# A change to a kernel

A Trainium2 kernel in Tile for eight cores. Each change is traced through the code before it is run; then its result is given, and at the end why.

## The inputs

From the reference program:

~~~python
D_MODEL = 1024
BATCH = 1
SEQ = 1024
DEPTH = 1
PLE_DIM = 256
D_CONF = D_MODEL // 2
D_SC = D_MODEL // 2
N_GROUPS_CONF = 8
N_GROUPS_SC = 8
CONF_KERNEL = 31
SC_KERNEL = 3
FFN_KERNEL = 3
D_FF = 2816
EPS = 1e-6
W_IN_COLS = 2 * D_CONF + 3 * D_SC + 2 * D_MODEL
GRID_W = 64
CTX_LEN = 256
D_MIX = D_MODEL
D_ATTN = D_MIX // 2
D_POOL = D_MIX - D_ATTN
MLA_HEADS = 4
QK_NOPE_DIM = 128
QK_ROPE_DIM = 64
QK_HEAD_DIM = QK_NOPE_DIM + QK_ROPE_DIM
V_HEAD_DIM = D_ATTN // MLA_HEADS
Q_LORA_RANK = 256
KV_LORA_RANK = 128
ROPE_AXIS_DIM = QK_ROPE_DIM // 2
ROPE_BASE = 10000.0
POOL_WINDOWS = (2, 4, 8, 16)
POOL_GROUPS = len(POOL_WINDOWS)
POOL_GROUP_DIM = D_POOL // POOL_GROUPS
Q_BLOCK = 128
NORM_EPS = 1e-6
OFF_CQ = 0
OFF_CKV = OFF_CQ + Q_LORA_RANK
OFF_KR = OFF_CKV + KV_LORA_RANK
OFF_GA = OFF_KR + QK_ROPE_DIM
OFF_PIN = OFF_GA + D_ATTN
OFF_GP = OFF_PIN + D_POOL
D_IN_PROJ = OFF_GP + D_POOL
_drawn_inputs = setup_float32
def setup_float32(seed=0):
    out = dict(first_inputs(seed))
    for name, value in second_inputs(seed + 1).items():
        if name != "x":
            out[name + "_2"] = value
    return out
def setup_float32(seed=0):
    import zlib
    import numpy as np
    out = dict(_drawn_inputs(seed))
    spreads = {}
    factors = {'b_gate': 8.0,
     'conv_a_b': 4.79,
     'ln_a_g': 3.21,
     'ln_a_b': 8.0,
     'conv_f_b': 6.214,
     'g_ple': 7.987,
     'ctx_2': 8.0,
     'c_ctx_2': 8.0,
     'b_mod_2': 5.488,
     'norm_g_2': 3.107,
     'q_lora_g_2': 8.0,
     'w_uq_2': 4.478,
     'kv_lora_g_2': 8.0,
     'q_norm_g_2': 8.0,
     'k_norm_g_2': 8.0,
     'pool_scale_2': 4.412}
    for name, (base, spread) in spreads.items():
        noise = np.random.default_rng([zlib.crc32(name.encode()), seed]).standard_normal(out[name].shape)
        drawn = base * np.exp(spread * noise) if base else spread * noise
        out[name] = __import__('jax').numpy.asarray(drawn.astype(out[name].dtype))
    for name, factor in factors.items():
        out[name] = (out[name] * factor).astype(out[name].dtype)
    return out
def setup_inputs():
    return {k: jnp.asarray(v).astype(jnp.bfloat16) for k, v in setup_float32(0).items()}
~~~

## The kernel

This version passes the check below. Parts that the changes do not touch are left out, as marked.

~~~python
import numpy as np
from concourse import mybir, bass
BF = mybir.dt.bfloat16
FP = mybir.dt.float32
HF = mybir.dt.float16
I32 = mybir.dt.int32
ACT = mybir.ActivationFunctionType
OP = mybir.AluOpType
AX = mybir.AxisListType
EPS = 1e-6
ALL8 = ("core_a", "core_b", "hbm")
GROUPS = [list(range(8))]
# ... lines 13 to 22 left out
def _tables():
    t = np.zeros((8, 128, 1 + 512 + 512), np.float32)
    pos = np.arange(1024)
    inv = 10000.0 ** (-np.arange(16, dtype=np.float32) / 16)
    ar = (pos // 64)[:, None].astype(np.float32) * inv
    ac = (pos % 64)[:, None].astype(np.float32) * inv
    ang = np.concatenate([ar, ar, ac, ac], -1)
    cos, sin = np.cos(ang), np.sin(ang)
    d = np.arange(128) % 64
    for c in range(8):
        t[c, :, 0] = 0.0 if c == 0 else 1.0
        rows = 128 * c + np.arange(128)
        j = np.arange(128)
        qr = (j % 8) * 128 + 16 * c + j // 8
        t[c, :, 1:129] = cos[rows][:, d].T
        t[c, :, 129:257] = sin[rows][:, d].T
        t[c, :, 257:385] = cos[qr][:, d].T
        t[c, :, 385:513] = sin[qr][:, d].T
        for g, w in enumerate((2, 4, 8, 16)):
            lo = np.clip(rows - w // 2, 0, 1024)
            hi = np.clip(rows - w // 2 + w, 0, 1024)
            t[c, :, 513 + 128 * g : 641 + 128 * g] = 1.0 / (hi - lo)
    return t
def _rot():
    m = np.zeros((128, 128), np.float16)
    for b in (0, 64):
        for h in (0, 32):
            for i in range(16):
                m[b + h + 16 + i, b + h + i] = -1.0
                m[b + h + i, b + h + 16 + i] = 1.0
    return m
def kernel(tc, ins, outs):
    nc = tc.nc
    pid = nc.partition_id()
# ... lines 57 to 67 stand in the diff
        return ap.unsqueeze(2).to_broadcast([ap.shape[0], ap.shape[1], n])
    def midb(ap, k):
        return ap.unsqueeze(1).to_broadcast([ap.shape[0], k, ap.shape[1]])
    def kview(ap, cols):
        return ap.rearrange("(k p) n -> p k n", p=128)[:, :, cols]
    def preload(name):
        S.preload_act_table_set(name)
    TANH, LNEXP, GELU = "exp_and_others", "natural_log_exp_and_others", "gelu_apprx_tanh_and_others"
    preload(TANH)
    pvs_ = {}
    for t in "ABCD":
        pvs_[t] = st([128, 128], BF, "pv" + t)
        V.memset(pvs_[t][:], 0.0)
    ones = st([128, 128], BF, "ones")
    V.memset(ones[:], 1.0)
    ident = st([128, 128], BF, "ident")
    ident16 = st([128, 128], HF, "ident16")
    G.affine_select(out=ident[:], in_=ones[:], pattern=[[1, 128]], compare_op=OP.is_equal, fill=0.0, base=0,
                    channel_multiplier=-1)
    V.tensor_copy(ident16[:], ident[:])
    ident2 = st([128, 128], BF, "ident2")
    V.tensor_scalar(ident2[:], ident[:], 2.0, None, OP.mult)
    epsc = st([128, 3], FP, "epsc")
    V.memset(epsc[:, 0:1], EPS)
    V.memset(epsc[:, 1:2], EPS * EPS)
    V.memset(epsc[:, 2:3], 192 * EPS)
    def onesc(v, name):
        t = st([128, 128], BF, name)
        V.memset(t[:], v)
        return t
    o1024, o512, o256, o128, ohalf = (onesc(v, "o%d" % i) for i, v in
                                      enumerate((1.0 / 1024, 1.0 / 512, 1.0 / 256, 1.0 / 128, 0.5)))
    omask = st([128, 2, 128], BF, "omask")
# ... lines 101 to 103 left out
    W = {}
    col = {}
    def wload(key, src, k, n):
        t = wp.tile([128, 4096], BF, name="w_" + key, tag="w")
        v = t[:, 0 : k * n].rearrange("p (k n) -> p k n", k=k)
        nc.sync.dma_start(out=v, in_=src)
        W[key] = v
    rows = {t: 0 for t in "ABCD"}
    def vec(t, key, ap):
# ... lines 113 to 115 left out
        col[key] = (t, r)
        rows[t] = r + n
        assert rows[t] <= 128, rows
    def vrow(t, key, ap):
        vec(t, key, ap.rearrange("(r c) -> r c", c=128))
    def flatw(key):
        return ins[key][0].rearrange("k (t c) -> (k t) c", c=128)
    s1g = tc.sbuf_pool(name="s1", bufs=1)
    s1 = s1g.__enter__()
    x = ins["x"][0]
    tab = st([128, 1025], FP, "tab")
    tv = tab_d[:, :, :]
    ctxr = st([32, 1024], BF, "ctxr")
    pr = st([128, 256], BF, "pr")
# ... lines 130 to 168 left out
    for key, src in (("gq", "q_norm_g_2"), ("gk", "k_norm_g_2")):
# ... lines 170 to 193 left out
    def pt(n, w, dt=FP):
        t = psp.tile([128, 512], FP, name="mm", tag="mm")
        v = t[:] if dt == FP else t[:].bitcast(dt)
        return v[:, 0 : n * w].rearrange("p (n w) -> p n w", n=n)
    def stat(w, n=1):
        t = pss.tile([128, 512], FP, name="st", tag="st")
        return t[:, 0:w] if n == 1 else t[:, 0 : n * w].rearrange("p (n w) -> p n w", n=n)
    def mm(out, pairs):
        n = len(pairs)
        for i, (a, b) in enumerate(pairs):
            T.matmul(out, a, b, start=(i == 0), stop=(i == n - 1))
    def zmm(key, mt, out, rhs, K=8):
        w = W[key]
        mm(out, [(w[:, k, mt * 128 : mt * 128 + 128], rhs(k)) for k in range(K)])
    def rsqrt(out, in_, eps, scale=None):
# ... lines 209 to 220 left out
    def lnexp(out, in_, bias):
        sh = list(out.shape)
        t = sb.tile([128, 512], FP, name="lnt", tag="lnt", bufs=2)[0 : sh[0], 0 : int(np.prod(sh[1:]))]
        if len(sh) == 3:
            t = t.rearrange("p (a b) -> p a b", a=sh[1])
        S.activation(t, in_, ACT.Ln, bias=bias)
        S.activation(out, t, ACT.Exp, scale=-0.5)
    pvT = {t: sb.tile([128, 128], FP, name="pvT" + t) for t in "ABCD"}
    def pv_ready(t):
        ps = pt(1, 128, BF)[:, 0, :]
        T.transpose(ps, pvs_[t][:], ident[:])
        V.tensor_copy(pvT[t][:], ps)
    def pcol(key, i=0, n=1):
        t, r = col[key]
        return pvT[t][:, r + i : r + i + n]
# ... lines 236 to 252 left out
        ps = pt(2, 160)
# ... lines 254 to 265 left out
        G.affine_select(out=da[:, :, ct, :], in_=bcast(pvT["B"][:, ct : ct + 121 : 4], 128),
                        pattern=[[0, 31], [1, 128]], compare_op=OP.is_equal, fill=0.0, base=0, channel_multiplier=-1)
    db = st([128, 12, 128], BF, "db")
    G.affine_select(out=db[:], in_=bcast(pcol("conv_b_w", 0, 12), 128), pattern=[[0, 12], [1, 128]],
                    compare_op=OP.is_equal, fill=0.0, base=0, channel_multiplier=-1)
# ... lines 271 to 277 left out
        ps = pt(2, 158)
# ... lines 279 to 282 left out
        ps = pt(2, 158)
# ... lines 284 to 286 left out
    ps = pt(8, 128, BF)
# ... lines 288 to 294 left out
        ps = pt(2, 130)
# ... lines 296 to 301 left out
        ps = pt(2, 128)
# ... lines 303 to 312 left out
        ps = pt(2, 130)
# ... lines 314 to 317 left out
    ps = pt(4, 128)
# ... lines 319 to 322 left out
    ps = pt(4, 128)
# ... lines 324 to 329 left out
        ps = pt(4, 128)
# ... lines 331 to 341 left out
    sq = st([128, 4, 128], BF, "sq")
# ... lines 343 to 347 left out
    rs = st([128, 128], FP, "rs_ln")
    rsqrt(rs[:], var, EPS)
    V.tensor_tensor(c[:], c[:], midb(rs[:], 4), OP.mult)
# ... lines 351 to 353 left out
    for ct in range(4):
        S.activation(ta[:, ct, :], c[:, ct, :], ACT.Tanh, scale=lng_h[:, ct : ct + 1], bias=lng_h[:, 4 + ct : 5 + ct])
        V.tensor_scalar(c[:, ct, :], c[:, ct, :], pcol("ln_a_g", ct), pcol("ln_a_b", ct), OP.mult, OP.add)
    V.scalar_tensor_tensor(as16[:], ta[:], 1.0, c[:], OP.add, OP.mult)
# ... lines 358 to 361 left out
    for g in range(2):
        es = slice(4 * g, 4 * g + 4)
        pa = pt(4, 128)
        pb = pt(4, 128)
        for i in range(4):
            zmm("bout", 4 * g + i, pb[:, i, :], lambda k: s16[:, k, :], K=4)
        V.scalar_tensor_tensor(m2[:, es, :], tgb[:, es, :], 1.0, pb, OP.add, OP.mult)
        for i in range(4):
            zmm("aout", 4 * g + i, pa[:, i, :], lambda k: as16[:, k, :], K=4)
        V.scalar_tensor_tensor(m1[:, es, :], tga[:, es, :], 1.0, pa, OP.add, OP.mult)
        V.scalar_tensor_tensor(m16[:, es, :], m1[:, es, :], 0.5, m2[:, es, :], OP.mult, OP.add)
    pv_ready("C")
    preload(LNEXP)
    cur["p"] = sb
    x1 = sb.tile([128, 8, 128], FP, name="x1", tag="x13")
    sqt = st([128, 8, 128], BF, "sqt")
# ... lines 378 to 380 left out
    ss = stat(128)
    for g in range(2):
        es = slice(4 * g, 4 * g + 4)
        ps = pt(4, 128)
        for i in range(4):
            zmm("wo%d" % g, i, ps[:, i, :], lambda k: m16[:, k, :])
        V.scalar_tensor_tensor(x1[:, es, :], ps, 0.5, xT[:, es, :], OP.mult, OP.add)
        S.activation(sqt[:, es, :], x1[:, es, :], ACT.Square)
        G.tensor_tensor(xg[:, es, :], x1[:, es, :], bcast(pcol("g_ffn", 4 * g, 4), 128), OP.mult)
        for k in range(4 * g, 4 * g + 4):
            T.matmul(ss, o1024[:], sqt[:, k, :], start=(k == 0), stop=(k == 7))
    lnexp(rsf[:], ss, epsc[:, 0:1])
    preload(GELU)
    s1g.__exit__(None, None, None)
    s2g = tc.sbuf_pool(name="s2", bufs=1, reuse_waits="tile")
    s2 = s2g.__enter__()
    cur["p"] = s2
    h2g = s2.tile([128, 2, 8, 512], HF, name="h2g", tag="big")
    with tc.collective(replica_groups=GROUPS, shared_outs=[h2g[:]], sems=2) as cx:
        for g in range(2):
            es = slice(4 * g, 4 * g + 4)
            V.tensor_tensor(h2[:, es, :], xg[:, es, :], midb(rsf[:], 4), OP.mult)
            inc = cx.remote_dma_broadcast_einops(h2g[:, g], h2[:, es, :].rearrange("p k w -> p (k w)"),
                                                 remote_sem=cx.sems[g], repeat="R p f -> S p R f")
        for g in range(2):
            cx.wait_inc(cx.sems[g], inc, acquire=[h2g[:, g]])
    dn = wp.tile([128, 4096], BF, name="w_dn", tag="w")[:, 0:3072].rearrange("p (k n) -> p k n", k=3)
    V.tensor_copy(dn[:, 0, 0:1], h2g[:, 1, 7, 0:1])
# ... lines 409 to 414 stand in the diff
        wload("pg%d" % i, kview(ins["w_ple_gate"][0], slice(512 * i, 512 * i + 512)), 8, 512)
    w2 = ins["w_in_2"][0]
    t = wp.tile([128, 4096], BF, name="w2a", tag="w")
    wq = t[:].rearrange("p (k n) -> p k n", k=8)
    nc.sync.dma_start(out=wq[:, :, 0:448], in_=kview(w2, slice(0, 448)))
    nc.sync.dma_start(out=wq[:, :, 448:512], in_=kview(w2, slice(384, 448)))
    wload("pin", kview(w2, slice(960, 1472)), 8, 512)
    t = wp.tile([128, 4096], BF, name="wsm", tag="w")
    wuq = t[:, 0:1536].rearrange("p (k n) -> p k n", k=2)
    wukv = t[:, 1536:2560]
    wpool = t[:, 2560:3072].rearrange("p (g n) -> p g n", g=4)
    rotm = t[:, 3072:3200].bitcast(HF)
    nc.sync.dma_start(out=wuq, in_=ins["w_uq_2"][0].rearrange("(k p) n -> p k n", p=128))
    nc.sync.dma_start(out=wukv, in_=ins["w_ukv_2"][0])
    nc.sync.dma_start(out=wpool, in_=ins["w_pool_2"][0].rearrange("g p n -> p g n"))
# ... lines 430 to 437 stand in the diff
    cc = pcol("c_2", 0, 16)
    S.activation(ct_[:], cc, ACT.Tanh, scale=0.5)
    V.scalar_tensor_tensor(ct_[:], ct_[:], 1.0, cc, OP.add, OP.mult)
    V.tensor_scalar(cs[:].rearrange("p k j -> p j k"), ct_[:].rearrange("p (j k) -> p j k", j=2), 0.5, None, OP.mult)
    sx = st([32, 1], FP, "sx")
    V.scalar_tensor_tensor(sqt[0:32].rearrange("p a b -> p (a b)"), ctxr[:], 1.0, ctxr[:], OP.mult, OP.mult, accum_out=sx[:])
    rc_ = st([32, 1], FP, "rc_")
    rsqrt(rc_[:], sx[:], EPS, 1.0 / 1024)
    dc = st([32, 32], HF, "dc")
    V.tensor_scalar(dc[:], ident16[0:32, 0:32], rc_[:], None, OP.mult)
    ps = pt(3, 2)
    for m in range(3):
        mm(ps[:, m, :], [(mod_w[:, k, m * 128 : m * 128 + 128], cs[:, k, :]) for k in range(8)])
    modl = st([128, 6], FP, "modl")
    V.tensor_copy(modl[:].rearrange("p (m j) -> p m j", j=2), ps)
    cx32 = st([128, 8, 32], FP, "cx32")
    ps = pt(8, 32)
    for k in range(8):
        T.matmul(ps[:, k, :], ctxr[:, k * 128 : k * 128 + 128], dc[:], start=(k == 0), stop=(k == 7))
    V.tensor_copy(cx32[:], ps)
    modg = st([128, 8, 6], FP, "modg")
# ... lines 459 to 464 stand in the diff
    ff = st([128, 3, 1024], BF, "ff")
    MW = (128, 128, 96)
    def up_mm(ps, mt, h, c, ks):
        w = MW[mt]
        for k in ks:
            T.matmul(ps[0:w, :], W["up%d" % (k // 4)][:, k % 4, h, 128 * mt : 128 * mt + w],
                     h2g[:, k // 4, 4 * c : 4 * c + 4, (k % 4) * 128 : (k % 4) * 128 + 128],
                     start=(k == 0), stop=(k == 7))
    def cfw(k, mt):
        return pcol("cfw%d" % k, mt) if mt < 2 else pcol("cfwt", k)
    def gate_copy(pg, mt, c):
        w = MW[mt]
        S.copy(gs[0:w, mt, 2 + 512 * c : 514 + 512 * c], pg[0:w, :])
    def gate_tail(pv, mt, c):
        w = MW[mt]
        o = 512 * c
        fg = s2.tile([128, 512], FP, name="fg", tag="fg", bufs=2)
        ge = s2.tile([128, 512], FP, name="ge", tag="ge", bufs=2)
        b = pcol("cfb", mt) if mt < 2 else pcol("cfb2")
        V.tensor_scalar(fg[0:w, :], gs[0:w, mt, o : o + 512], cfw(0, mt)[0:w], b[0:w], OP.mult, OP.add)
        for k in (1, 2):
            V.scalar_tensor_tensor(fg[0:w, :], gs[0:w, mt, o + k : o + k + 512], cfw(k, mt)[0:w], fg[0:w, :],
                                   OP.mult, OP.add)
        S.activation(ge[0:w, :], fg[0:w, :], ACT.Gelu_apprx_tanh)
        V.tensor_tensor(ff[0:w, mt, o : o + 512], ge[0:w, :], pv[0:w, :], OP.mult)
    def bank():
        return pt(1, 512)[:, 0, :]
# ... lines 492 to 497 left out
    for n in range(6):
        c, mt = divmod(n, 3)
        if c == 0:
            pg, pv = b0[mt]
        else:
            pg, pv = bank(), bank()
            up_mm(pg, mt, 0, 1, range(8))
            up_mm(pv, mt, 1, 1, range(8))
        gate_copy(pg, mt, c)
        if todo:
# ... lines 508 to 518 stand in the diff
                for i in range(4):
                    m = 4 * g + i
                    ps = bank()
                    for kt in range(3):
                        w = MW[kt]
                        T.matmul(ps, dn[0:w, kt, m * 128 : m * 128 + 128], ff[0:w, kt, 512 * c : 512 * c + 512],
                                 start=(kt == 0), stop=(kt == 2))
                    dst = part[g][:, 4 * c : 4 * c + 4, 128 * i : 128 * i + 128]
                    src = ps.rearrange("p (r w) -> p r w", r=4)
                    if i % 2 == 0:
                        S.copy(dst, src)
                    else:
                        V.tensor_copy(dst, src)
            inc = cx.remote_dma_broadcast_einops(red[g][:], part[g], remote_sem=cx.sems[g],
# ... lines 533 to 573 stand in the diff
    for g in range(2):
# ... lines 575 to 580 stand in the diff
        for k in range(4 * g, 4 * g + 4):
            T.matmul(ss, o1024[:], sqt[:, k, :], start=(k == 0), stop=(k == 7))
    lnexp(rsf[:], ss, epsc[:, 0:1])
    preload(TANH)
    for g in range(2):
        es = slice(4 * g, 4 * g + 4)
        V.tensor_tensor(h3[:, es, :], xg[:, es, :], midb(rsf[:], 4), OP.mult)
    x3 = sb.tile([128, 8, 128], FP, name="x3", tag="x13")
    tp = s2.tile([128, 8, 128], FP, name="tp")
    ss1, ss2 = stat(128), stat(128)
    for g in range(2):
        ps = pt(4, 128)
        es = slice(4 * g, 4 * g + 4)
        for i in range(4):
            zmm("pg%d" % g, i, ps[:, i, :], lambda k: h3[:, k, :])
        S.activation(tp[:, es, :], ps, ACT.Tanh, scale=0.5)
    preload(LNEXP)
    for g in range(2):
        es = slice(4 * g, 4 * g + 4)
        V.scalar_tensor_tensor(tp[:, es, :], tp[:, es, :], 1.0, pvs[:, es, :], OP.add, OP.mult)
        V.tensor_tensor(x3[:, es, :], x2[:, es, :], tp[:, es, :], OP.add)
        S.activation(sqt[:, es, :], x3[:, es, :], ACT.Square)
        G.tensor_tensor(xg[:, es, :], x3[:, es, :], bcast(gfs[:, es], 128), OP.mult)
    mm(ss1, [(o1024[:], sqt[:, k, :]) for k in range(8)])
    mm(ss2, [(ogf[:, k, :], sqt[:, k, :]) for k in range(8)])
# ... lines 606 to 613 stand in the diff
        V.tensor_tensor(hh[:, es, 0:128], xg[:, es, :], bcast(mod[:, es, 0], 128), OP.add)
    s2g.__exit__(None, None, None)
# ... lines 616 to 787 stand in the diff
        Sx = {}
        def scores(h):
            s = Sx[h] = pa.tile([128, 1536], FP, name="Sx", tag="S")
            kv = KVp[h // 2]
            o = 160 * (h % 2)
            for (c0, n) in ((0, 512), (512, 512), (1024, 256)):
                r = c0 // 128
                if n == 512:
                    kn_, kr_ = kv[:, r : r + 4, o : o + 128], kv[:, r : r + 4, 320:448]
                else:
                    kn_, kr_ = kv[:, :, o + 128 : o + 160], kv[:, :, 448:480]
                mm(s[:, c0 : c0 + n], [(qn[:, h, :], kn_), (qrr[:, h, :], kr_)])
        P, sm, mx = {}, {}, {}
        def rowmax(h):
            mx[h] = s3.tile([128, 1], FP, name="mx", tag="mx", bufs=3)
            V.tensor_reduce(mx[h][:], Sx[h][:, 0:1280], AX.X, OP.max, negate=True)
        def expo(h):
            P[h] = s3.tile([128, 1280], HF, name="P", tag="P", bufs=3)
            sm[h] = s3.tile([128, 1], FP, name="sm", tag="sm", bufs=3)
            S.activation(P[h][:], Sx[h][:, 0:1280], ACT.Exp, bias=mx[h][:], accum_out=sm[h][:])
        def norm(h):
            V.reciprocal(sm[h][:], sm[h][:])
            V.tensor_scalar(P[h][:], P[h][:], sm[h][:], None, OP.mult)
        def transp(h):
            PT = s3.tile([128, 10, 128], HF, name="PT", tag="PT", bufs=2)
            for g in range(2):
                pq = pa.tile([128, 512], FP, name="pq", tag="q")
                pv_ = pq[:].bitcast(HF)[:, 0:640].rearrange("p (n w) -> p n w", n=5)
                for i in range(5):
                    t = 5 * g + i
                    T.transpose(pv_[:, i, :], P[h][:, t * 128 : t * 128 + 128], ident16[:])
                if g == 0:
                    V.tensor_copy(PT[:, 0:5, :], pv_)
# ... lines 821 to 834 stand in the diff
                for n, k in enumerate(ks):
                    T.matmul(o, br[:, k, :], wog[g][:, k, :], start=(first and n == 0), stop=(last and n == len(ks) - 1))
# ... lines 837 to 874 stand in the diff
                V.tensor_copy(yr[:, 0:512], o)
            else:
                S.copy(yr[:, 512:1024], o)
        with tc.collective(replica_groups=GROUPS, shared_outs=[fin[0], fin[1]], sems=2) as cx:
            for g in range(2):
                inc = cx.remote_dma_broadcast_einops(fin[g], yr[:, 512 * g : 512 * g + 512], remote_sem=cx.sems[g],
                                                     repeat="R p f -> S p R f")
            for g in range(2):
                cx.wait_inc(cx.sems[g], inc, acquire=[fin[g]])
        for g in range(2):
# ... lines 885 to 887 stand in the diff
~~~

## The check

Each version is built for the chip and then run in the instruction-level simulator with its race detector on. The run must end, and the outputs must be finite and agree with the reference within bounds. A version can fail by a data race, a semaphore race, a deadlock, NaN or inf, wrong values, a read of memory that it has not written, or a refusal by the build. The simulator fills memory that was never written with NaN and refuses most reads of bytes that still belong to an earlier tile. Tile gives a tile its slot at its first write; tiles of one tag take their slots in the order in which the code first writes them, while other ready work may be reordered; a deadlock over slots is found when the kernel is built. The race detector takes semaphore waits and drains, with what follows from them, as order. Queue order serves between TensorE's matmuls and transposes, except in the row-tile case below; on another engine it does not order a compute instruction's write after an earlier compute instruction's read, whatever the distance. It also counts as data races, when nothing orders them, two engines on one PSUM bank and 32-partition quadrant, reads included; two matmuls from different row tiles of one tiling mode into one bank and quadrant; and two Pool instructions in which different Q7 cores both read or both write the same 16 partitions, the cores being counted from each operand's start partition. A wait on an engine's compute instruction covers its earlier compute instructions. Most reads of SBUF or PSUM bytes last written under another tensor's name are refused, padding included.

## Change 1, to the kernel above

~~~diff
--- before.py
+++ after.py
@@ -57,11 +57,13 @@
     tab_d = nc.inline_tensor(_tables(), name="tables")
     rot_d = nc.inline_tensor(_rot(), name="rotm")
     with tc.sbuf_pool(name="sb", bufs=1) as sb, tc.sbuf_pool(name="wp", bufs=11) as wp:
-        with tc.manual_schedule(engines={mybir.EngineType.Activation, mybir.EngineType.Pool}):
-            _body(tc, nc, pid, tab_d, rot_d, sb, wp, ins, outs)
+        _body(tc, nc, pid, tab_d, rot_d, sb, wp, ins, outs)
 def _body(tc, nc, pid, tab_d, rot_d, sb, wp, ins, outs):
     V, S, G, T = nc.vector, nc.scalar, nc.gpsimd, nc.tensor
     cur = {"p": sb}
+    E = mybir.EngineType
+    order = tc.manual_schedule(engines={E.Activation, E.Pool})
+    order.__enter__()
     def st(shape, dt, name):
         return cur["p"].tile(shape, dt, name=name)
     def bcast(ap, n):
@@ -409,6 +411,8 @@
     wd = ins["w_down"][0]
     nc.sync.dma_start(out=dn[:, 0:2, :], in_=wd[0:256, :].rearrange("(k p) n -> p k n", p=128))
     nc.sync.dma_start(out=dn[0:96, 2, :], in_=wd[256:352, :])
+    for i in range(2):
+        wload("out%d" % i, kview(ins["w_out_2"][0], slice(512 * i, 512 * i + 512)), 8, 512)
     wload("ple", ins["w_ple"][0].rearrange("(k p) n -> p k n", p=128), 2, 1024)
     nc.sync.dma_start(out=tab[:, 1:], in_=tv[bass.ds(pid, 1), :, 1:].rearrange("a p f -> (a p) f"))
     for i in range(2):
@@ -430,8 +434,6 @@
     nc.sync.dma_start(out=rotm, in_=rot_d[:, :])
     wload("ga", kview(w2, slice(448, 960)), 8, 512)
     wload("gp", kview(w2, slice(1472, 1984)), 8, 512)
-    for i in range(2):
-        wload("out%d" % i, kview(ins["w_out_2"][0], slice(512 * i, 512 * i + 512)), 8, 512)
     cur["p"] = sb
     ct_ = st([128, 16], FP, "ct_")
     cs = st([128, 8, 2], HF, "cs")
@@ -459,6 +461,33 @@
     with tc.collective(replica_groups=GROUPS, shared_outs=[modg[:]], sems=1) as cx:
         inc = cx.remote_dma_broadcast_einops(modg[:], modl[:], remote_sem=cx.sems[0], repeat="R p f -> S p R f")
         cx.wait_inc(cx.sems[0], inc, acquire=[modg[:]])
+    mod = sb.tile([128, 24, 2], FP, name="mod")
+    scg = sb.tile([128, 8, 2], FP, name="scg")
+    V.tensor_tensor(mod[:], modg[:].rearrange("p r (m j) -> p (r m) j", j=2), bcast(pcol("bmod", 0, 24), 2), OP.add)
+    V.scalar_tensor_tensor(scg[:], mod[:, 8:16, :], 1.0, bcast(pcol("norm_g_2", 0, 8), 2), OP.add, OP.mult)
+    cur["p"] = sb
+    hh = st([128, 8, 160], HF, "hh")
+    V.tensor_tensor(cx32[:], cx32[:], bcast(scg[:, :, 1], 32), OP.mult)
+    V.tensor_tensor(hh[:, :, 128:160], cx32[:], bcast(mod[:, 0:8, 1], 32), OP.add)
+    gfs = st([128, 8], FP, "gfs")
+    V.tensor_tensor(gfs[:], scg[:, :, 0], pcol("g_final", 0, 8), OP.mult)
+    gf2 = st([128, 8], FP, "gf2")
+    V.tensor_tensor(gf2[:], pcol("g_final", 0, 8), pcol("g_final", 0, 8), OP.mult)
+    ogf = st([128, 8, 128], HF, "ogf")
+    V.tensor_scalar(ogf[:], bcast(gf2[:], 128), 1.0 / 1024, None, OP.mult)
+    edg = st([128, 10, 64], HF, "edg")
+    qrr = st([128, 4, 128], HF, "qrr")
+    gk2 = st([128, 2], FP, "gk2")
+    V.tensor_scalar(gk2[:, 0:1], pcol("gk"), float(np.sqrt(192.0)), None, OP.mult)
+    V.tensor_scalar(gk2[:, 1:2], pcol("gk2"), float(np.sqrt(192.0)), None, OP.mult)
+    gB = st([128, 1024], HF, "gB")
+    for g in range(2):
+        ps = pt(4, 128)
+        for i in range(4):
+            dg = s2.tile([128, 128], HF, name="dg", tag="dg", bufs=2)
+            V.tensor_scalar(dg[:], ident16[:], mod[:, 16 + 4 * g + i, 0:1], None, OP.mult)
+            mm(ps[:, i, :], [(ones[:], dg[:])])
+        S.copy(gB[:, 512 * g : 512 * g + 512], ps.rearrange("p n w -> p (n w)"))
     cur["p"] = s2
     gs = st([128, 3, 1026], FP, "gs")
     V.memset(gs[:, :, 0:2], 0.0)
@@ -508,11 +537,15 @@
             gate_tail(*todo)
         todo = (pv, mt, c)
     gate_tail(*todo)
+    wog = []
+    for g in range(2):
+        w = W["out%d" % g].bitcast(HF)
+        for k in range(8):
+            G.tensor_tensor(w[:, k, :], W["out%d" % g][:, k, :], gB[:, 512 * g : 512 * g + 512], OP.mult)
+        wog.append(w)
     part_ = s2.tile([128, 2, 8, 512], HF, name="part", tag="big")
     part = [part_[:, i] for i in range(2)]
     red = [s2.tile([128, 8, 512], HF, name="red%d" % i) for i in range(2)]
-    mod = sb.tile([128, 24, 2], FP, name="mod")
-    scg = sb.tile([128, 8, 2], FP, name="scg")
     with tc.collective(replica_groups=GROUPS, shared_outs=[red[0][:], red[1][:]], sems=2) as cx:
         for g in range(2):
             for c in range(2):
@@ -533,41 +566,20 @@
                                                  rearrange="R p S f -> S p R f")
         for g in range(2):
             cx.wait_inc(cx.sems[g], inc, acquire=[red[g][:]])
-    V.tensor_tensor(mod[:], modg[:].rearrange("p r (m j) -> p (r m) j", j=2), bcast(pcol("bmod", 0, 24), 2), OP.add)
-    V.scalar_tensor_tensor(scg[:], mod[:, 8:16, :], 1.0, bcast(pcol("norm_g_2", 0, 8), 2), OP.add, OP.mult)
+    preload(LNEXP)
+    pvs = s2.tile([128, 8, 128], FP, name="pvs")
+    def ple():
+        pT = s2.tile([128, 2, 128], BF, name="pT")
+        ps = pt(2, 128, BF)
+        for k in range(2):
+            T.transpose(ps[:, k, :], pr[:, k * 128 : k * 128 + 128], ident[:])
+        S.copy(pT[:], ps)
+        for g in range(2):
+            ps = pt(4, 128)
+            for i in range(4):
+                zmm("ple", 4 * g + i, ps[:, i, :], lambda k: pT[:, k, :], K=2)
+            S.activation(pvs[:, 4 * g : 4 * g + 4, :], ps, ACT.Copy, scale=0.5)
     cur["p"] = sb
-    hh = st([128, 8, 160], HF, "hh")
-    V.tensor_tensor(cx32[:], cx32[:], bcast(scg[:, :, 1], 32), OP.mult)
-    V.tensor_tensor(hh[:, :, 128:160], cx32[:], bcast(mod[:, 0:8, 1], 32), OP.add)
-    gfs = st([128, 8], FP, "gfs")
-    V.tensor_tensor(gfs[:], scg[:, :, 0], pcol("g_final", 0, 8), OP.mult)
-    gf2 = st([128, 8], FP, "gf2")
-    V.tensor_tensor(gf2[:], pcol("g_final", 0, 8), pcol("g_final", 0, 8), OP.mult)
-    ogf = st([128, 8, 128], HF, "ogf")
-    V.tensor_scalar(ogf[:], bcast(gf2[:], 128), 1.0 / 1024, None, OP.mult)
-    gk2 = st([128, 2], FP, "gk2")
-    V.tensor_scalar(gk2[:, 0:1], pcol("gk"), float(np.sqrt(192.0)), None, OP.mult)
-    V.tensor_scalar(gk2[:, 1:2], pcol("gk2"), float(np.sqrt(192.0)), None, OP.mult)
-    gB = st([128, 1024], HF, "gB")
-    for g in range(2):
-        ps = pt(4, 128)
-        for i in range(4):
-            dg = s2.tile([128, 128], HF, name="dg", tag="dg", bufs=2)
-            V.tensor_scalar(dg[:], ident16[:], mod[:, 16 + 4 * g + i, 0:1], None, OP.mult)
-            mm(ps[:, i, :], [(ones[:], dg[:])])
-        S.copy(gB[:, 512 * g : 512 * g + 512], ps.rearrange("p n w -> p (n w)"))
-    pT = s2.tile([128, 2, 128], BF, name="pT")
-    ps = pt(2, 128, BF)
-    for k in range(2):
-        T.transpose(ps[:, k, :], pr[:, k * 128 : k * 128 + 128], ident[:])
-    S.copy(pT[:], ps)
-    pvs = s2.tile([128, 8, 128], FP, name="pvs")
-    for g in range(2):
-        ps = pt(4, 128)
-        for i in range(4):
-            zmm("ple", 4 * g + i, ps[:, i, :], lambda k: pT[:, k, :], K=2)
-        S.activation(pvs[:, 4 * g : 4 * g + 4, :], ps, ACT.Copy, scale=0.5)
-    preload(LNEXP)
     x2 = s2.tile([128, 8, 128], FP, name="x2")
     h3 = s2.tile([128, 8, 128], HF, name="h3")
     ss = stat(128)
@@ -575,6 +587,8 @@
         es = slice(4 * g, 4 * g + 4)
         ps = pt(4, 128)
         mm(ps.rearrange("p n w -> p (n w)"), [(ident16[:], red[g][:, s, :]) for s in range(8)])
+        if g == 0:
+            ple()
         V.tensor_tensor(x2[:, es, :], ps, x1[:, es, :], OP.add)
         S.activation(sqt[:, es, :], x2[:, es, :], ACT.Square)
         G.tensor_tensor(xg[:, es, :], x2[:, es, :], bcast(pcol("g_ple", 4 * g, 4), 128), OP.mult)
@@ -606,8 +620,16 @@
     e1 = st([128, 128], FP, "e1")
     S.activation(e1[:], ss1, ACT.Identity, scale=epsc[:, 0:1], bias=epsc[:, 1:2])
     V.tensor_tensor(e1[:], e1[:], ss2, OP.add)
+    rs3 = st([128, 128], FP, "rs3")
+    l3 = st([128, 128], FP, "l3")
+    S.activation(l3[:], ss1, ACT.Ln, bias=epsc[:, 0:1])
     lnexp(rsf[:], e1[:], 0.0)
-    rs3 = st([128, 128], FP, "rs3")
+    S.activation(rs3[:], l3[:], ACT.Exp, scale=-0.5)
+    pshalf = st([128, 4], FP, "pshalf")
+    V.tensor_scalar(pshalf[:], pcol("pool_scale_2", 0, 4), 0.5, None, OP.mult)
+    V.memset(qrr[:], 0.0)
+    V.memset(edg[:, 0:1, :], 0.0)
+    V.memset(edg[:, 9:10, :], 0.0)
     for g in range(2):
         es = slice(4 * g, 4 * g + 4)
         V.tensor_tensor(xg[:, es, :], xg[:, es, :], midb(rsf[:], 4), OP.mult)
@@ -616,172 +638,167 @@
     s3g = tc.sbuf_pool(name="s3", bufs=1, reuse_waits="tile")
     s3 = s3g.__enter__()
     cur["p"] = s3
-    def lat(n0, n, w, okey, gkey, out, name):
-        ps = pt(n, w)
-        for i in range(n):
-            mm(ps[:, i, :], [(wq[:, k, n0 + i * 128 : n0 + i * 128 + 128], hh[:, k, 0:w]) for k in range(8)])
-        sq = st([128, n, w], BF, name + "sq")
-        S.activation(sq[:], ps, ACT.Square)
-        rs = st([128, w], FP, name + "rs")
-        def fin():
-            ss = stat(w)
-            mm(ss, [(okey[:], sq[:, i, :]) for i in range(n)])
-            lnexp(rs[:], ss, epsc[:, 0:1])
-            for i in range(n):
-                V.scalar_tensor_tensor(out[:, i, :], ps[:, i, :], pcol(gkey, i), rs[:], OP.mult, OP.mult)
-        return fin
+    order.__exit__(None, None, None)
+    order = tc.manual_schedule(engines={E.Activation, E.Pool, E.PE, E.DVE})
+    order.__enter__()
+    def wqmm(out, n0, w):
+        mm(out, [(wq[:, k, n0 : n0 + 128], hh[:, k, 0:w]) for k in range(8)])
+    def zpin(i):
+        zmm("pin", i, upin[:, i, :], lambda k: hh[:, k, 0:128])
     ckv = st([128, 160], HF, "ckv")
     cq = st([128, 256], HF, "cq")
-    krp_g = [st([128, 480], HF, "GB%d" % g) for g in range(2)]
-    lat(256, 1, 160, o128, "kv_lora_g_2", ckv[:].unsqueeze(1), "ckv")()
+    GB = [st([128, 480], HF, "GB%d" % g) for g in range(2)]
+    cqg = st([128, 8, 256], HF, "cqg")
+    ed = st([128, 64], HF, "ed")
+    KVp = [st([128, 8, 480], HF, "KV%d" % g) for g in range(2)]
+    KVc = st([128, 8, 160], HF, "KVc")
+    ps_cq = pt(2, 128)
+    for i in range(2):
+        wqmm(ps_cq[:, i, :], 128 * i, 128)
+    sq_cq = st([128, 2, 128], BF, "sq_cq")
+    S.activation(sq_cq[:], ps_cq, ACT.Square)
+    ps_ckv = pt(1, 160)[:, 0, :]
+    wqmm(ps_ckv, 256, 160)
     krp = pt(1, 160)[:, 0, :]
-    mm(krp, [(wq[:, k, 384:512], hh[:, k, :]) for k in range(8)])
-    lat(0, 2, 128, o256, "q_lora_g_2", cq[:].rearrange("p (n w) -> p n w", n=2), "cq")()
+    wqmm(krp, 384, 160)
+    ss = stat(128)
+    mm(ss, [(o256[:], sq_cq[:, i, :]) for i in range(2)])
+    rcq = st([128, 128], FP, "rcq")
+    lnexp(rcq[:], ss, epsc[:, 0:1])
+    sq_ckv = st([128, 160], BF, "sq_ckv")
+    S.activation(sq_ckv[:], ps_ckv, ACT.Square)
+    ss = stat(160)
+    mm(ss, [(o128[:], sq_ckv[:])])
+    rckv = st([128, 160], FP, "rckv")
+    lnexp(rckv[:], ss, epsc[:, 0:1])
+    for i in range(2):
+        V.scalar_tensor_tensor(cq[:, 128 * i : 128 * i + 128], ps_cq[:, i, :], pcol("q_lora_g_2", i), rcq[:],
+                               OP.mult, OP.mult)
+    kr16 = st([128, 160], HF, "kr16")
+    V.tensor_scalar(kr16[:], krp, gk2[:, 1:2], None, OP.mult)
     krs = st([128, 160], BF, "krs")
     S.activation(krs[:], krp, ACT.Square)
-    U = st([128, 4, 144], FP, "U")
-    upin = pt(4, 128)
-    for i in range(4):
-        zmm("pin", i, upin[:, i, :], lambda k: hh[:, k, 0:128])
-    ed = st([128, 64], HF, "ed")
-    edv = ed[:].rearrange("p (g e) -> p g e", g=4)
-    V.tensor_copy(edv[:, :, 0:8], upin[:, :, 0:8])
-    V.tensor_copy(edv[:, :, 8:16], upin[:, :, 120:128])
-    edg = st([128, 10, 64], HF, "edg")
-    V.memset(edg[:, 0:1, :], 0.0)
-    V.memset(edg[:, 9:10, :], 0.0)
+    ps_rot = pt(1, 128)[:, 0, :]
+    mm(ps_rot, [(rotm, kr16[:, 0:128])])
+    krt = st([128, 128], FP, "krt")
+    V.tensor_tensor(krt[:], kr16[:, 0:128], tab[:, 1:129], OP.mult)
+    V.scalar_tensor_tensor(ckv[:], ps_ckv, pcol("kv_lora_g_2"), rckv[:], OP.mult, OP.mult)
+    krr = st([128, 160], FP, "krr")
+    V.tensor_tensor(krr[:, 0:128], ps_rot, tab[:, 129:257], OP.mult)
+    V.tensor_copy(krr[:, 128:160], kr16[:, 128:160])
+    V.tensor_tensor(krr[:, 0:128], krr[:, 0:128], krt[:], OP.add)
+    ksq = st([128, 4, 160], BF, "ksq")
     kps = []
-    ksq = st([128, 4, 160], BF, "ksq")
     for g in range(2):
         ps = pt(2, 160)
         for i in range(2):
             h = 2 * g + i
             mm(ps[:, i, :], [(wukv[:, 256 * h : 256 * h + 128], ckv[:])])
         kps.append(ps)
-    cqg = st([128, 8, 256], HF, "cqg")
-    def rope(src16, n, cos, sin, out, name):
-        ps = pt(1, n * 128)[:, 0, :]
-        mm(ps, [(rotm, src16)])
-        t1 = st([128, n, 128], FP, name + "1")
-        s3_ = src16.rearrange("p (n w) -> p n w", n=n)
-        V.tensor_tensor(t1[:], s3_, midb(cos, n), OP.mult)
-        o3 = out.rearrange("p (n w) -> p n w", n=n)
-        V.tensor_tensor(o3, ps.rearrange("p (n w) -> p n w", n=n), midb(sin, n), OP.mult)
-        V.tensor_tensor(o3, o3, t1[:], OP.add)
-    kr16 = st([128, 160], HF, "kr16")
-    V.tensor_scalar(kr16[:], krp, gk2[:, 1:2], None, OP.mult)
-    krr = st([128, 160], FP, "krr")
-    rope(kr16[:, 0:128], 1, tab[:, 1:129], tab[:, 129:257], krr[:, 0:128], "kro")
-    V.tensor_copy(krr[:, 128:160], kr16[:, 128:160])
-    KVp = [st([128, 8, 480], HF, "KV%d" % g) for g in range(2)]
-    KVc = st([128, 8, 160], HF, "KVc")
-    rk = st([128, 2, 160], FP, "rk0"), st([128, 2, 160], FP, "rk1")
-    with tc.collective(replica_groups=GROUPS, shared_outs=[cqg[:], edg[:, 1:9, :], KVp[0][:], KVp[1][:], KVc[:]], sems=5) as cx:
-        i3 = cx.remote_dma_broadcast_einops(cqg[:], cq[:], remote_sem=cx.sems[3], repeat="R p f -> S p R f")
-        i4 = cx.remote_dma_broadcast_einops(edg[:, 1:9, :], ed[:], remote_sem=cx.sems[4], repeat="R p f -> S p R f")
+        S.activation(ksq[:, 2 * g : 2 * g + 2, :], ps, ACT.Square)
+    upin = pt(4, 128)
+    rk = []
+    for g in range(2):
+        ss = stat(160, 2)
+        T.matmul(ss, ones[:], ksq[:, 2 * g : 2 * g + 2, :], start=True, stop=False)
+        T.matmul(ss, ohalf[:], midb(krs[:], 2), start=False, stop=True)
+        rk.append(st([128, 2, 160], FP, "rk%d" % g))
+        lnexp(rk[g][:], ss, epsc[:, 2:3])
+        V.scalar_tensor_tensor(GB[g][:, 0:320].rearrange("p (h w) -> p h w", h=2), kps[g], gk2[:, 0:1], rk[g][:],
+                               OP.mult, OP.mult)
+        for j in range(2):
+            sl = slice(64 * j, 64 * j + 64)
+            V.tensor_tensor(GB[g][sl, 320:480], krr[sl, :], rk[g][sl, j, :], OP.mult)
+    zpin(0)
+    zpin(1)
+    with tc.collective(replica_groups=GROUPS, shared_outs=[cqg[:], edg[:, 1:9, :], KVp[0][:], KVp[1][:], KVc[:]],
+                       sems=5) as cx:
+        def send(i, dst, src):
+            return cx.remote_dma_broadcast_einops(dst, src, remote_sem=cx.sems[i], repeat="R p f -> S p R f")
+        i0 = send(0, cqg[:], cq[:])
+        i1 = send(1, KVp[0][:], GB[0][:])
+        i1 = send(2, KVp[1][:], GB[1][:])
+        cx.wait_inc(cx.sems[0], i0, acquire=[cqg[:]])
+        cqs = st([128, 2, 16, 8], HF, "cqs")
+        for k in range(2):
+            V.tensor_copy(cqs[:, k, :, :].rearrange("p i n -> p n i"), cqg[:, :, bass.ds(pid * 16 + 128 * k, 16)])
+        cqv = cqs[:].rearrange("p k i n -> p k (i n)")
+        qn_ps = pt(4, 128)
+        qr_ps = pt(2, 128)
+        for h in range(4):
+            mm(qn_ps[:, h, :], [(wuq[:, k, 192 * h : 192 * h + 128], cqv[:, k, :]) for k in range(2)])
+        for h in range(4):
+            sl = slice(64 * (h % 2), 64 * (h % 2) + 64)
+            mm(qr_ps[sl, h // 2, :], [(wuq[:, k, 192 * h + 128 : 192 * h + 192], cqv[:, k, :]) for k in range(2)])
+        zpin(2)
+        zpin(3)
+        edv = ed[:].rearrange("p (g e) -> p g e", g=4)
+        qsq = st([128, 6, 128], BF, "qsq")
+        S.activation(qsq[:, 0:4, :], qn_ps, ACT.Square)
+        S.activation(qsq[:, 4:6, :], qr_ps, ACT.Square)
+        qr16 = st([128, 256], HF, "qr16")
+        V.tensor_scalar(qr16[:].rearrange("p (n w) -> p n w", n=2), qr_ps, pcol("gq2"), None, OP.mult)
+        V.tensor_copy(edv[:, :, 0:8], upin[:, :, 0:8])
+        V.tensor_copy(edv[:, :, 8:16], upin[:, :, 120:128])
+        i4 = send(3, edg[:, 1:9, :], ed[:])
+        i5 = send(4, KVc[:], ckv[:])
         for g in range(2):
-            S.activation(ksq[:, 2 * g : 2 * g + 2, :], kps[g], ACT.Square)
-            ss = stat(160, 2)
-            T.matmul(ss, ones[:], ksq[:, 2 * g : 2 * g + 2, :], start=True, stop=False)
-            T.matmul(ss, ohalf[:], midb(krs[:], 2), start=False, stop=True)
-            lnexp(rk[g][:], ss, epsc[:, 2:3])
-            V.scalar_tensor_tensor(krp_g[g][:, 0:320].rearrange("p (h w) -> p h w", h=2), kps[g], gk2[:, 0:1], rk[g][:],
-                                   OP.mult, OP.mult)
-            for j in range(2):
-                sl = slice(64 * j, 64 * j + 64)
-                V.tensor_tensor(krp_g[g][sl, 320:480], krr[sl, :], rk[g][sl, j, :], OP.mult)
-            i1 = cx.remote_dma_broadcast_einops(KVp[g][:], krp_g[g][:], remote_sem=cx.sems[g], repeat="R p f -> S p R f")
-        i2 = cx.remote_dma_broadcast_einops(KVc[:], ckv[:], remote_sem=cx.sems[2], repeat="R p f -> S p R f")
-        cx.wait_inc(cx.sems[3], i3, acquire=[cqg[:]])
-        cx.wait_inc(cx.sems[4], i4, acquire=[edg[:, 1:9, :]])
-        for g in range(2):
-            cx.wait_inc(cx.sems[g], i1, acquire=[KVp[g][:]])
-        cx.wait_inc(cx.sems[2], i2, acquire=[KVc[:]])
-    lnexp(rs3[:], ss1, epsc[:, 0:1])
-    S.copy(U[:, :, 8:136], upin)
-    cqs = st([128, 2, 16, 8], HF, "cqs")
-    for k in range(2):
-        V.tensor_copy(cqs[:, k, :, :].rearrange("p i n -> p n i"), cqg[:, :, bass.ds(pid * 16 + 128 * k, 16)])
-    cqv = cqs[:].rearrange("p k i n -> p k (i n)")
-    qn_ps = pt(4, 128)
-    qr_ps = pt(2, 128)
-    for h in range(4):
-        mm(qn_ps[:, h, :], [(wuq[:, k, 192 * h : 192 * h + 128], cqv[:, k, :]) for k in range(2)])
-    for h in range(4):
-        sl = slice(64 * (h % 2), 64 * (h % 2) + 64)
-        mm(qr_ps[sl, h // 2, :], [(wuq[:, k, 192 * h + 128 : 192 * h + 192], cqv[:, k, :]) for k in range(2)])
-    qsq = st([128, 6, 128], BF, "qsq")
-    S.activation(qsq[:, 0:4, :], qn_ps, ACT.Square)
-    S.activation(qsq[:, 4:6, :], qr_ps, ACT.Square)
-    qr16 = st([128, 2, 128], HF, "qr16")
-    V.tensor_scalar(qr16[:], qr_ps, pcol("gq2"), None, OP.mult)
+            cx.wait_inc(cx.sems[1 + g], i1, acquire=[KVp[g][:]])
+        cx.wait_inc(cx.sems[3], i4, acquire=[edg[:, 1:9, :]])
+        cx.wait_inc(cx.sems[4], i5, acquire=[KVc[:]])
     ss = stat(128, 4)
     T.matmul(ss.rearrange("p n w -> p (n w)"), ones[:], qsq[:, 0:4, :].rearrange("p n w -> p (n w)"), start=True, stop=False)
     for h in range(4):
         T.matmul(ss[:, h, :], omask[:, h % 2, :], qsq[:, 4 + h // 2, :], start=False, stop=(h == 3))
     rq = st([128, 4, 128], FP, "rq")
     lnexp(rq[:], ss, epsc[:, 2:3])
+    ps_rot = pt(2, 128)
+    mm(ps_rot.rearrange("p n w -> p (n w)"), [(rotm, qr16[:])])
+    qrt = st([128, 2, 128], FP, "qrt")
     qro = st([128, 2, 128], FP, "qro")
-    rope(qr16[:].rearrange("p n w -> p (n w)"), 2, tab[:, 257:385], tab[:, 385:513],
-         qro[:].rearrange("p n w -> p (n w)"), "qro")
+    V.tensor_tensor(qrt[:], qr16[:].rearrange("p (n w) -> p n w", n=2), midb(tab[:, 257:385], 2), OP.mult)
+    V.tensor_tensor(qro[:], ps_rot, midb(tab[:, 385:513], 2), OP.mult)
+    V.tensor_tensor(qro[:], qro[:], qrt[:], OP.add)
     qn = st([128, 4, 128], HF, "qn")
     V.scalar_tensor_tensor(qn[:], qn_ps, pcol("gq"), rq[:], OP.mult, OP.mult)
-    qrr = st([128, 4, 128], HF, "qrr")
-    V.memset(qrr[:], 0.0)
     for j in range(2):
         sl = slice(64 * j, 64 * j + 64)
         V.tensor_tensor(qrr[sl, j:4:2, :], qro[sl], rq[sl, j:4:2, :], OP.mult)
     preload(TANH)
+    U = st([128, 4, 144], FP, "U")
+    S.copy(U[:, :, 8:136], upin)
     sga = st([128, 4, 128], FP, "sga")
     sgp = st([128, 4, 128], FP, "sgp")
-    for key, dst in (("ga", sga), ("gp", sgp)):
-        ps = pt(4, 128)
-        for i in range(4):
-            zmm(key, i, ps[:, i, :], lambda k: hh[:, k, 0:128])
-        S.activation(dst[:], ps, ACT.Tanh, scale=0.5)
-        V.scalar_tensor_tensor(dst[:], dst[:], 1.0, ps, OP.add, OP.mult)
+    ga_ps = pt(4, 128)
+    for i in range(4):
+        zmm("ga", i, ga_ps[:, i, :], lambda k: hh[:, k, 0:128])
+    S.activation(sga[:], ga_ps, ACT.Tanh, scale=0.5)
+    V.scalar_tensor_tensor(sga[:], sga[:], 1.0, ga_ps, OP.add, OP.mult)
     x4 = h2
     G.tensor_tensor(xg[:], x3[:], bcast(pcol("g_final", 0, 8), 128), OP.mult)
     G.tensor_tensor(x4[:], xg[:], midb(rs3[:], 8), OP.mult)
     br = st([128, 8, 128], HF, "br")
-    cT = st([128, 10, 128], HF, "cT")
     ckc = st([128, 8, 32], HF, "ckc")
     G.tensor_copy(ckc[:], KVc[:, :, 128:160])
-    for g in range(2):
-        ps = pt(5, 128, HF)
-        for i in range(5):
-            t = 5 * g + i
-            if t < 8:
-                src = KVc[:, t, 0:128]
-            else:
-                src = ckc[:, 4 * (t - 8) : 4 * (t - 8) + 4, :].rearrange("p r w -> p (r w)")
-            T.transpose(ps[:, i, :], src, ident16[:])
-        V.tensor_copy(cT[:, 5 * g : 5 * g + 5, :], ps)
     eL = edg[:, bass.ds(pid, 1), :].rearrange("p a (g e) -> p (a g) e", g=4)
     eR = edg[:, bass.ds(pid + 2, 1), :].rearrange("p a (g e) -> p (a g) e", g=4)
-    V.tensor_copy(U[:, :, 0:8], eL[:, :, 8:16])
-    V.tensor_copy(U[:, :, 136:144], eR[:, :, 0:8])
+    G.tensor_copy(U[:, :, 0:8], eL[:, :, 8:16])
+    G.tensor_copy(U[:, :, 136:144], eR[:, :, 0:8])
     S1, S2, S3, S4 = (st([128, 4, 144], FP, "S%d" % i) for i in range(4))
-    V.tensor_tensor(S1[:, :, 0:143], U[:, :, 0:143], U[:, :, 1:144], OP.add)
-    V.tensor_tensor(S2[:, 1:4, 0:141], S1[:, 1:4, 0:141], S1[:, 1:4, 2:143], OP.add)
-    V.tensor_tensor(S3[:, 2:4, 0:137], S2[:, 2:4, 0:137], S2[:, 2:4, 4:141], OP.add)
-    V.tensor_tensor(S4[:, 3:4, 0:129], S3[:, 3:4, 0:129], S3[:, 3:4, 8:137], OP.add)
+    G.tensor_tensor(S1[:, :, 0:143], U[:, :, 0:143], U[:, :, 1:144], OP.add)
+    G.tensor_tensor(S2[:, 1:4, 0:141], S1[:, 1:4, 0:141], S1[:, 1:4, 2:143], OP.add)
+    G.tensor_tensor(S3[:, 2:4, 0:137], S2[:, 2:4, 0:137], S2[:, 2:4, 4:141], OP.add)
+    G.tensor_tensor(S4[:, 3:4, 0:129], S3[:, 3:4, 0:129], S3[:, 3:4, 8:137], OP.add)
     pl = st([128, 4, 128], FP, "pl")
     pl16 = st([128, 4, 128], HF, "pl16")
     rc = tab[:, 513:1025].rearrange("p (g w) -> p g w", g=4)
-    for g, Sx in enumerate((S1, S2, S3, S4)):
+    for g, Sk in enumerate((S1, S2, S3, S4)):
         o = 8 - (1 << g)
-        V.tensor_tensor(pl[:, g, :], Sx[:, g, o : o + 128], rc[:, g, :], OP.mult)
-    V.tensor_tensor(pl16[:], pl[:], U[:, :, 8:136], OP.subtract)
-    pshalf = st([128, 4], FP, "pshalf")
-    V.tensor_scalar(pshalf[:], pcol("pool_scale_2", 0, 4), 0.5, None, OP.mult)
+        G.tensor_tensor(pl[:, g, :], Sk[:, g, o : o + 128], rc[:, g, :], OP.mult)
+    G.tensor_tensor(pl16[:], pl[:], U[:, :, 8:136], OP.subtract)
+    cT = st([128, 10, 128], HF, "cT")
     ssg.__exit__(None, None, None)
     psg.__exit__(None, None, None)
-    wog = []
-    for g in range(2):
-        w = W["out%d" % g].bitcast(HF)
-        G.tensor_tensor(w, W["out%d" % g], midb(gB[:, 512 * g : 512 * g + 512], 8), OP.mult)
-        wog.append(w)
     yr = xg[:].rearrange("p a b -> p (a b)").bitcast(BF)
     fin = [wp.tile([128, 4096], BF, name="fin%d" % g, tag="w")[:].rearrange("p (r f) -> p r f", r=8) for g in range(2)]
     with tc.psum_pool(name="pa", bufs=2) as pa:
@@ -821,14 +838,6 @@
                 else:
                     S.copy(PT[:, 5:10, :], pv_)
             return PT
-        def values(h, PT):
-            po = pa.tile([128, 512], FP, name="po", tag="q")
-            mm(po[:, 0:128], [(cT[:, t, :], PT[:, t, :]) for t in range(10)])
-            ol = s3.tile([128, 128], HF, name="ol", tag="ol", bufs=2)
-            S.copy(ol[:], po[:, 0:128])
-            po2 = pa.tile([128, 512], FP, name="po2", tag="q")
-            mm(po2[:, 0:128], [(wukv[:, 256 * h + 128 : 256 * h + 256], ol[:])])
-            V.scalar_tensor_tensor(br[:, h, :], po2[:, 0:128], 0.5, sga[:, h, :], OP.mult, OP.mult)
         def outmm(ks, first, last):
             for g in range(2):
                 o = fo[:, 512 * g : 512 * g + 512]
@@ -837,38 +846,71 @@
                 if first:
                     for i in range(4):
                         T.matmul(o[:, 128 * i : 128 * i + 128], x4[:, 4 * g + i, :], ident16[:], start=False, stop=False)
+        def values1(h, PT):
+            po = pa.tile([128, 512], FP, name="po", tag="q")
+            mm(po[:, 0:128], [(cT[:, t, :], PT[:, t, :]) for t in range(10)])
+            ol = s3.tile([128, 128], HF, name="ol", tag="ol", bufs=2)
+            S.copy(ol[:], po[:, 0:128])
+            return ol
+        def values2(h, ol):
+            po2 = pa.tile([128, 512], FP, name="po2", tag="q")
+            mm(po2[:, 0:128], [(wukv[:, 256 * h + 128 : 256 * h + 256], ol[:])])
+            V.scalar_tensor_tensor(br[:, h, :], po2[:, 0:128], 0.5, sga[:, h, :], OP.mult, OP.mult)
         def pool_out():
             ps = pa.tile([128, 512], FP, name="pp", tag="q")[:].rearrange("p (n w) -> p n w", n=4)
             for g in range(4):
                 mm(ps[:, g, :], [(wpool[:, g, :], pl16[:, g, :])])
             for g in range(4):
                 V.scalar_tensor_tensor(br[:, 4 + g, :], ps[:, g, :], pshalf[:, g : g + 1], sgp[:, g, :], OP.mult, OP.mult)
+        def rows_of_ckv(g):
+            pq = pa.tile([128, 512], FP, name="pc", tag="q")
+            pv_ = pq[:].bitcast(HF)[:, 0:640].rearrange("p (n w) -> p n w", n=5)
+            for i in range(5):
+                t = 5 * g + i
+                src = KVc[:, t, 0:128] if t < 8 else ckc[:, 4 * (t - 8) : 4 * (t - 8) + 4, :].rearrange("p r w -> p (r w)")
+                T.transpose(pv_[:, i, :], src, ident16[:])
+            V.tensor_copy(cT[:, 5 * g : 5 * g + 5, :], pv_)
         scores(0)
-        scores(1)
         rowmax(0)
         expo(0)
+        scores(1)
         rowmax(1)
         expo(1)
+        gp_ps = pa.tile([128, 512], FP, name="gp", tag="q")[:].rearrange("p (n w) -> p n w", n=4)
+        for i in range(4):
+            zmm("gp", i, gp_ps[:, i, :], lambda k: hh[:, k, 0:128])
         norm(0)
+        S.activation(sgp[:], gp_ps, ACT.Tanh, scale=0.5)
+        V.scalar_tensor_tensor(sgp[:], sgp[:], 1.0, gp_ps, OP.add, OP.mult)
+        rows_of_ckv(0)
+        rows_of_ckv(1)
         PT = transp(0)
-        for h in range(4):
-            if h < 2:
-                scores(h + 2)
-                rowmax(h + 2)
-            if h < 3:
-                norm(h + 1)
-            values(h, PT)
-            if h < 2:
-                expo(h + 2)
-            if h == 0:
-                pool_out()
-            if h < 3:
-                PT = transp(h + 1)
-            if h == 1:
-                fo = pa.tile([128, 1536], FP, name="fo", tag="S")
-                outmm((4, 5, 6, 7, 0), True, False)
-            if h >= 1:
-                outmm((h,), False, h == 3)
+        scores(2)
+        rowmax(2)
+        norm(1)
+        ol = values1(0, PT)
+        expo(2)
+        PT = transp(1)
+        values2(0, ol)
+        scores(3)
+        rowmax(3)
+        norm(2)
+        ol = values1(1, PT)
+        expo(3)
+        pool_out()
+        PT = transp(2)
+        values2(1, ol)
+        ol = values1(2, PT)
+        norm(3)
+        fo = pa.tile([128, 1536], FP, name="fo", tag="S")
+        outmm((4, 5, 6, 7, 0), True, False)
+        PT = transp(3)
+        values2(2, ol)
+        outmm((1,), False, False)
+        ol = values1(3, PT)
+        outmm((2,), False, False)
+        values2(3, ol)
+        outmm((3,), False, True)
         for g in range(2):
             o = fo[:, 512 * g : 512 * g + 512]
             if g == 0:
@@ -885,3 +927,4 @@
             nc.sync.dma_start(out=outs[0][0].rearrange("(r p) n -> p r n", p=128)[:, :, 512 * g : 512 * g + 512],
                               in_=fin[g])
     s3g.__exit__(None, None, None)
+    order.__exit__(None, None, None)
~~~

### Trace

1. The diff, hunk by hunk.
 - Setup: one `manual_schedule` around `_body` becomes `order`, entered inside it for Activation and Pool.
 - After `dn`: the `out0`/`out1` loads (pool `wp`, tag "w") move ahead of `ple`; they leave the place after `gp`.
 - After the `modg` collective: `mod`, `scg`, `hh[:, :, 128:160]`, `gfs`, `gf2`, `ogf`, `gk2` and `gB` move up. `edg` and `qrr` move from `s3` to `sb`.
 - After the FFN loop: `wog` is built there, in 16 Pool instructions.
 - After the `red` collective: `pT`/`pvs` go into `ple()`, called at g == 0; `preload(LNEXP)` moves up.
 - Before `s3`: `l3` and `rs3` are made early; `pshalf` and the memsets of `qrr` and `edg` move.
 - `s3`: a second schedule adds PE and DVE. Projections, five-semaphore collective and pooling (now on Pool) are reordered.
 - Attention: `values` is split, `gp` and the `cT` transposes move into pool `pa`, and the loop is written out.

2. Weight slots. `wp` has `bufs=11`. From `dn` on, the new order is dn, out0, out1, ple, pg0, pg1, w2a, pin, wsm, ga, gp: eleven tiles. `up0` and `up1` are still read by `up_mm`, so dn through wsm plus those two make 11, and ga and gp wait for up releases (or later ones). Does the FFN now wait on something behind ga? It needs `gB` only through PSUM tag "mm", since the two gB banks are first written before those of `b0`. gB needs `mod`, hence the `modg` collective. That needs `mod_w`, `cs` and `modl`, not ga or gp. The sync engine is not in either manual set, so a slot-blocked load need not be placed ahead of other ready work. No cycle is seen. `fin0` and `fin1` later take slots of finished tiles such as dn, ple and pg0.

3. Moved vector reads. `pcol("bmod", 0, 24)`, `pcol("norm_g_2", 0, 8)`, `pcol("g_final", 0, 8)`, `pcol("gk")` and `pcol("gk2")` now run before the FFN. They need their `pvT` filled. `pv_ready("C")` stands far above. The other calls are in left-out lines, as is the table assignment. `pcol("c_2", 0, 16)` was already read above this point, so second-half vectors were at least partly ready. No printed line in the move's span calls `pv_ready`; lines 492 to 497 are not shown. Nothing printed shows a read before a write.

4. `hh`, `cx32`, `mod`. `cx32` is written from `ps` before the collective, `modg` is acquired by `wait_inc`, and `mod` then follows. `hh[:, :, 128:160]` is filled here and `hh[:, es, 0:128]` later, so all 160 columns exist before `wqmm(ps_ckv, 256, 160)`. The gB matmuls use `dg` with 2 buffers, and `S.copy` frees each bank.

5. `wog`. `w[:, k, :]` and `W["out%d" % g][:, k, :]` are the same bytes under bitcast, equal width, element on element. `gB[:, 512 * g : 512 * g + 512]` is [128, 512], matching one k. All operands are in SBUF, as Pool requires. All start at partition 0, so each Q7 core stays in its own 16 partitions. Data: out0/out1 loaded, gB copied by S; both precede in code order, and Tile inserts the waits.

6. `ple()`. At g == 0 the bank `ps` holding the red sum is live, then one transpose bank and two product banks. Each is read by S in program order before the next is needed. The Square of x2 stands behind these S instructions, but for their data they depend only on `pr`, `ident` and W["ple"]. `ps` inside `ple` is a local name, so the outer `ps` survives. `pvs` is filled before `V.scalar_tensor_tensor(tp...)`. Copy sits in every table set by the Trainium skill's ScalarE page. Closed.

7. `rs3`. `l3` = Ln(ss1 + eps), then Exp with scale -0.5: the same value as before, with LNEXP active. `ss1` is now released earlier, which eases the stat pool.

8. In-order PE and DVE in `s3`: can a PSUM tile need a slot held by a reader later in program order? The "mm" sequence is ps_cq, ps_ckv, krp, ps_rot, kps0, kps1, upin, qn_ps, qr_ps, ps_rot, ga_ps. ps_cq is last read by the cq products, krp by `krs`, ps_ckv by `ckv`, all before kps0. kps0 and kps1 finish in the `rk` loop before zpin(0). While qn_ps and qr_ps fill, only upin is also live; the second ps_rot makes four. At most four are live at once (the first three, or those last four). `pt`'s buffer count is left out, but the FFN's `b0` kept three pairs in that pool. No cycle.

9. `upin` is filled in two parts: zpin(0), zpin(1), then zpin(2), zpin(3) after other banks' matmuls. Each `mm` ends its eight-step group before another starts in that bank. A later start clears written-bits, not data, per the Trainium skill's PSUM page. Both `edv` copies and `S.copy(U...)` follow zpin(3). Correct.

10. The collective. Sends: sems[0] cq, sems[1] GB0, sems[2] GB1, then the wait on sems[0], later sems[3] ed and sems[4] ckv. Every semaphore gets one send and one wait; `i1` serves the two equal-sized KV sends. Does the early wait hang across cores? For its data, send 0 on each core needs only cq; sends 1 and 2 need local GB. No core's first three sends need any data received here. The last waits follow all sends. No cycle, and no semaphore is shared between streams.

11. Contents: GB columns 0:320 from kps, 320:480 in two partition halves; all 480 written. `edg` rows 0 and 9 by memset, 1:9 by the collective. `qrr` is zeroed before its halves are set. krr columns 0:128 and 128:160 are both set. `gk2`, `rotm` and `tab` are loaded earlier.

12. Pooling on Pool. S1 to S4, `pl`, `pl16`, `rc` and U are SBUF tiles; upin reaches U by S. The slices 0:143, 0:141, 0:137, 0:129 are unchanged, so reads stay in written columns (g=3: o=0, 0:128; g=0: o=7, 7:135). `eL`/`eR` now index with pid on Pool; indices 0..7 and 2..9 fit edg's ten rows. The use of pid was on other engines; whether Pool holds it rests on `nc.partition_id()`, for which no limit is printed.

13. Attention slots. "S" takes Sx0, Sx1, Sx2, Sx3, fo with 2 buffers: Sx2 follows expo(0), Sx3 follows expo(1), fo follows expo(2). "q" takes gp, pc0, pc1, two pq, two Sx-independent po/pq and so on; pc1 needs gp, read by the sgp stt before `rows_of_ckv`. "Sx-independent" is loose wording: after the first pq pair comes po for head 0, then the pair for head 1, then po2 for head 0. Each tile's reader is issued before the second next tile. P[3] needs P[0], done in transp(0). PT2 needs PT0, read in values1(0); PT3 needs PT1, read in values1(1). `ol` for head 2 needs ol of head 0, read in values2(0). No cycle. The S banks and q banks come to 3 x 2 + 2 = 8.

14. Operand names: values1(1) gets PT of transp(1), values1(2) of transp(2), values1(3) of transp(3); `ol` pairs likewise. outmm order is 4,5,6,7,0 with start, then 1, 2, 3 with stop. br[4..7] come from pool_out, and br[1], br[2], br[3] from values2 before their use. `cT` is filled by both `rows_of_ckv` calls before values1(0). Tanh for sgp and Exp share `exp_and_others`, preloaded.

15. Space. `sb` gains edg 1280, qrr 1024 and l3 512 bytes, while `s3` loses edg and qrr. The totals of `sb` and `s1` are in left-out lines, so no sum can be formed.

16. Weighing. No fault is established. The riskiest new access is the `cqs` read of `cqg` inside the open collective; `cx.wait_inc(cx.sems[0], i0, acquire=[cqg[:]])` before it closes it. The residue is SBUF space and the unseen `pv_ready` placement. The forecast is that the version passes.

Verdict before the run: it passes the check (chance of passing: 77 in 100).

### Result

The version passed the check.

## Why change 1 passed

A near version deadlocked:

~~~text
concourse.bass_interp.DeadlockException: Deadlock detected!
Core 0, ins I-1607, BassTilePoolBoundary (release boundary of pool s2) from kernel.py::636 deadlocked waiting for instruction I-1854, InstTensorTensor from kernel.py::778 to complete in instruction I-1607
Core 0, ins I-1607, BassTilePoolBoundary (release boundary of pool s2) from kernel.py::636 deadlocked waiting for instruction I-2050, InstTensorScalarPtr from kernel.py::863 to complete in instruction I-1607
Core 0, ins I-1607, BassTilePoolBoundary (release boundary of pool s2) from kernel.py::636 deadlocked waiting for instruction I-2051, InstTensorScalarPtr from kernel.py::863 to complete in instruction I-1607
[cut]
~~~

From that version to this one:

~~~diff
--- before.py
+++ after.py
@@ -580,4 +580,5 @@
                 zmm("ple", 4 * g + i, ps[:, i, :], lambda k: pT[:, k, :], K=2)
             S.activation(pvs[:, 4 * g : 4 * g + 4, :], ps, ACT.Copy, scale=0.5)
+    cur["p"] = sb
     x2 = s2.tile([128, 8, 128], FP, name="x2")
     h3 = s2.tile([128, 8, 128], HF, name="h3")
~~~

The pool chosen for late tiles is the fragile point. `st` allocates from `cur["p"]`, which is set to `s2` before `gs`. This change puts `ple()` after the `red` collective and keeps `cur["p"] = sb` behind it, so `e1`, `rs3`, `l3` and `pshalf` come from `sb`.

Two of them outlive `s2g.__exit__`: `rs3` is read by `G.tensor_tensor(x4[:], xg[:], midb(rs3[:], 8), OP.mult)`, and `pshalf` by the four products in `pool_out`.

The near version lacks only that line, so those tiles fall into `s2`. Its release boundary, I-1607, then waits for I-1854, an InstTensorTensor from line 778 (the `x4` product, by counting lines from the diff's hunk headers, less the one missing line), and for I-2050 and I-2051, InstTensorScalarPtr from line 863 (by the same count, the products in `pool_out`). All are issued after the boundary, behind work of `s3`, and those of `pool_out` behind work of `pa` as well, so the boundary and its readers wait on each other. The printed lines show the boundary's wait; the wait in the other direction is read from the code.

The rule, from the message: a pool's release boundary waits for every reader of its tiles, so no tile may be read by work that cannot run before that release. In the kernel before this change, `rs3` was made under `sb` and `pshalf` under `s3`. In this version `e1` and `l3` are last read before the exit. `edg` and `qrr` are allocated in the earlier hunk, before `cur["p"] = s2`, so they stay in `sb` in both versions.

On a chip. No chip run of this version is shown, and a pass in the simulator leaves that open.

The trace in hindsight. No step asked which pool `st` used for `rs3` and `pshalf`; step 15 took `sb` for granted. So the pass was reached without closing the real risk.

Step 8 is false: "the second ps_rot makes four". `qr_ps` is last read by `qr16`, before that tile, leaving `upin`, `qn_ps` and `ps_rot`. Counted in code order, the maximum is three.

Step 15, "sb gains edg 1280, qrr 1024 and l3 512 bytes", omits `pshalf`, 16 bytes, moved from `s3`.

Step 16 ranks the `cqs` read as "The riskiest new access"; the near version shows a greater risk in the pool of `rs3` and `pshalf`.

Step 2 is false in "It needs `gB` only through PSUM tag". Activation is in the manual schedule, whose program order step 6 relies on, so the `S.copy` of `gate_copy` also stands behind the two copies into `gB`. Both paths lead to the `modg` collective, so the finding of no cycle is unchanged.

Steps 2, 3 and 8 leaned on left-out lines (`mod_w`, `pv_ready`, the `pt` buffers). The pass settles those doubts, the `sb` space and Pool's use of `pid`, for the check only.

To carry over. When allocations made through a current-pool variable are moved, find the pool set at each one and check that every later read comes before that pool's exit.
